# A change to a kernel

A Trainium2 kernel in raw Bass. Each change is traced through the code before it is run; then its result is given, and at the end why.

## The inputs

From the reference program:

~~~python
D_MODEL = 1024
BATCH = 1
SEQ = 128
DEPTH = 1
DEC_BATCH = 1
DEC_SEQ = 1024
PAST_LEN = 128
GRID_W = 64
D_MIX = D_MODEL
D_POOL = D_MIX // 2
D_LRU = D_MIX - D_POOL
D_IN = D_POOL + 2 * D_LRU
POOL_WINDOWS = (2, 4, 8, 16)
N_POOL_GROUPS = len(POOL_WINDOWS)
POOL_GROUP_W = D_POOL // N_POOL_GROUPS
N_LRU_HEADS = 8
LRU_HEAD_DIM = D_LRU // N_LRU_HEADS
CONV_W = 4
CONV_LEFT = CONV_W // 2
LRU_C = 8.0
N_EXPERTS = 16
EC_FACTOR = 2
D_EXPERT = 1024
N_MOD = 6
EPS = 1e-6
kernel_name = "hybrid_pool_rglru_ec_diffusion_step"
_drawn_inputs = setup_inputs
def setup_inputs(seed: int = 0) -> dict:
    key = jax.random.key(seed)
    ks = jax.random.split(key, 32)
    f32 = jnp.float32
    nrm = lambda k, shape, s: jax.random.normal(k, shape, f32) * s
    u = jax.random.uniform(ks[20], (DEPTH, 2, D_LRU), f32, 0.9, 0.999)
    sig = u ** (1.0 / LRU_C)
    lam = jnp.log(sig) - jnp.log1p(-sig)
    return {
        'x_prompt': nrm(ks[0], (BATCH, SEQ, D_MODEL), 1.0),
        'x_sample': nrm(ks[1], (DEC_BATCH, DEC_SEQ, D_MODEL), 1.0),
        'state_rglru': nrm(ks[2], (DEC_BATCH, DEPTH, 2, D_LRU), 0.5),
        'c': nrm(ks[3], (DEC_BATCH, D_MODEL), 1.0),
        'c_ctx': nrm(ks[4], (D_MODEL,), 1.0),
        'w_mod': nrm(ks[5], (DEPTH, D_MODEL, N_MOD * D_MODEL), 0.5 * D_MODEL ** -0.5),
        'b_mod': nrm(ks[6], (DEPTH, N_MOD * D_MODEL), 0.01),
        'g_norm_mix': 1.0 + nrm(ks[7], (DEPTH, D_MODEL), 0.02),
        'g_norm_ffn': 1.0 + nrm(ks[8], (DEPTH, D_MODEL), 0.02),
        'w_in': nrm(ks[9], (DEPTH, D_MODEL, D_IN), D_MODEL ** -0.5),
        'w_pool': nrm(ks[10], (DEPTH, N_POOL_GROUPS, POOL_GROUP_W, POOL_GROUP_W), POOL_GROUP_W ** -0.5),
        'pool_scale': 0.5 + nrm(ks[11], (DEPTH, D_POOL), 0.1),
        'w_conv': nrm(ks[12], (DEPTH, CONV_W, D_LRU), CONV_W ** -0.5),
        'b_conv': nrm(ks[13], (DEPTH, D_LRU), 0.01),
        'w_gate_a': nrm(ks[14], (DEPTH, 2, N_LRU_HEADS, LRU_HEAD_DIM, LRU_HEAD_DIM), LRU_HEAD_DIM ** -0.5),
        'b_gate_a': nrm(ks[15], (DEPTH, 2, N_LRU_HEADS, LRU_HEAD_DIM), 0.01),
        'w_gate_x': nrm(ks[16], (DEPTH, 2, N_LRU_HEADS, LRU_HEAD_DIM, LRU_HEAD_DIM), LRU_HEAD_DIM ** -0.5),
        'b_gate_x': nrm(ks[17], (DEPTH, 2, N_LRU_HEADS, LRU_HEAD_DIM), 0.01),
        'lru_lambda': lam,
        'w_out': nrm(ks[18], (DEPTH, D_MIX, D_MODEL), D_MIX ** -0.5),
        'w_router': nrm(ks[19], (DEPTH, D_MODEL, N_EXPERTS), D_MODEL ** -0.5),
        'w_exp_gate': nrm(ks[21], (DEPTH, N_EXPERTS, D_MODEL, D_EXPERT), D_MODEL ** -0.5),
        'w_exp_up': nrm(ks[22], (DEPTH, N_EXPERTS, D_MODEL, D_EXPERT), D_MODEL ** -0.5),
        'w_exp_down': nrm(ks[23], (DEPTH, N_EXPERTS, D_EXPERT, D_MODEL), D_EXPERT ** -0.5),
        'g_final': 1.0 + nrm(ks[24], (D_MODEL,), 0.02),
    }
def setup_inputs(seed=0):
    import zlib
    import numpy as np
    out = dict(_drawn_inputs(seed))
    spreads = {}
    factors = {'state_rglru': 2.879,
     'g_norm_mix': 5.114,
     'g_norm_ffn': 8.0,
     'pool_scale': 2.851,
     'b_gate_a': 8.0,
     'b_gate_x': 8.0,
     'g_final': 2.857}
    for name, (base, spread) in spreads.items():
        noise = np.random.default_rng([zlib.crc32(name.encode()), seed]).standard_normal(out[name].shape)
        drawn = base * np.exp(spread * noise) if base else spread * noise
        out[name] = __import__('jax').numpy.asarray(drawn.astype(out[name].dtype))
    for name, factor in factors.items():
        out[name] = (out[name] * factor).astype(out[name].dtype)
    return out
~~~

## The kernel

This version passes the check below. Parts that the changes do not touch are left out, as marked.

~~~python
from contextlib import ExitStack
import numpy as np
import concourse.bass as bass
from concourse import mybir
D = 1024
P = 128
KC = D // P
N_LAT, N_CTX = 1024, 128
T = N_LAT + N_CTX
NT = T // P
CTX_TILE = NT - 1
SEG = T // 3
# ... lines 13 to 17 left out
LC = 4
CONV_W = 4
NE, CAP_L, CAP_C = 16, 128, 16
CAP = CAP_L + CAP_C
# ... lines 22 to 25 left out
TILES_A = 4
# ... lines 27 to 29 left out
_at = 0
for _name, _n in (("b_mod", 48), ("g_mix", 8), ("g_ffn", 8), ("c", 8), ("c_ctx", 8), ("pool_scale", 4),
                  ("w_conv", 16), ("b_conv", 4), ("b_gate_a", 8), ("b_gate_x", 8), ("lam", 8)):
    ROWS[_name] = (_at, _at + _n)
    _at += _n
assert _at == P
SHIFT1, SCALE1, GATE1, SHIFT2, SCALE2, GATE2 = (8 * i for i in range(6))
NMOD1, NMOD2 = 8, 16
# ... lines 38 to 44 stand in the diff
    AX = mybir.AxisListType
    order = [("x", k) for k in range(KC)]
    order += [("M", 0), ("L", 0), ("M", 1), ("M", 2), ("L", 1), ("M", 3), ("G", 0, 0, 0), ("G", 0, 0, 1),
              ("P", 3), ("M", 4), ("G", 0, 1, 0), ("G", 0, 1, 1), ("P", 2), ("M", 5), ("G", 1, 0, 0), ("G", 1, 0, 1),
              ("L", 2), ("M", 6), ("G", 1, 1, 0), ("G", 1, 1, 1), ("L", 3), ("M", 7), ("G", 2, 0, 0), ("G", 2, 0, 1),
              ("P", 1), ("M", 8), ("G", 2, 1, 0), ("G", 2, 1, 1), ("P", 0), ("M", 9), ("G", 3, 0, 0), ("G", 3, 0, 1),
              ("E", 0), ("M", 10), ("G", 3, 1, 0), ("G", 3, 1, 1), ("E", 1), ("M", 11), ("E", 2), ("M", 12),
              ("M", 13), ("E", 3), ("M", 14), ("M", 15)]
# ... lines 53 to 57 left out
    units = [("mod", u) for u in range(NMOD1)]
    for j in order:
        if j[0] == "M":
            units.append(("mod", NMOD1 + j[1]))
# ... lines 62 to 74 left out
    y_rows = nc.dram_tensor("y_rows", [T, D], f32).ap()
    ctx = ExitStack()
    phase1, phase2, moe = ExitStack(), ExitStack(), ExitStack()
    def sb(name, shape, dt=f32, stack=ctx):
        return stack.enter_context(nc.sbuf_tensor(name, shape, dt))
    def sem(name):
        return ctx.enter_context(nc.semaphore(name))
    with ctx:
        ps = ctx.enter_context(nc.psum_tensor("ps", [P, 8, 512], f32))
# ... lines 84 to 86 left out
        assert slot(OUT0) == 0 and slot(MOE0) == D // UW
        raw = sb("raw", [P, RAW, KC, UW])
        ident = sb("ident", [P, P])
# ... lines 90 to 93 left out
        mod = sb("mod", [P, 48, 2])
# ... lines 95 to 100 left out
        sumsq = sb("sumsq", [P, 4, NT])
        rstd = sb("rstd", [P, 4, NT])
        w_r = sb("w_r", [P, KC, NE])
        logit_max = sb("logit_max", [P, NT])
        prob_sum = sb("prob_sum", [P, NT])
        prob_inv = sb("prob_inv", [P, NT])
        probs = sb("probs", [P, NT, NE])
        g_lat, i_lat = sb("g_lat", [CAP_L, NE]), sb("i_lat", [CAP_L, NE], u32)
# ... lines 109 to 116 stand in the diff
        h_t = sb("h_t", [P, KC, T], stack=phase1)
        h_flat = h_t[:, :, :].rearrange("p k t -> p (k t)")
        bc = h_flat[:, 0:6 * D].rearrange("p (v s d) -> p v s d", v=3, s=2)
        g2 = h_flat[:, 7 * D:9 * D].rearrange("p (s d) -> p s d", s=2)
        x_in_stack = ExitStack()
        x_in = sb("x_in", [P, NT, D], stack=x_in_stack)
        junk0 = sb("junk0", [P, D], stack=x_in_stack)
        rows_in = sb("rows_in", [P, P], stack=x_in_stack)
# ... lines 125 to 155 left out
        top_a, top_ai, top_af = sb("top_a", [NE, CAP_L], stack=phase2), sb("top_ai", [NE, CAP_L], u32, stack=phase2), sb("top_af", [NE, CAP_L], stack=phase2)
        top_b, top_bi = sb("top_b", [NE, CAP_L], stack=phase2), sb("top_bi", [NE, CAP_L], u32, stack=phase2)
        rev_b, rev_bf = sb("rev_b", [NE, CAP_L], stack=phase2), sb("rev_bf", [NE, CAP_L], stack=phase2)
        pair, pair_d = sb("pair", [CAP_L, 4, NE], stack=phase2), sb("pair_d", [CAP_L, 2, NE], stack=phase2)
        top_c, top_ci, top_cf = sb("top_c", [NE, CAP_C], stack=phase2), sb("top_ci", [NE, CAP_C], u32, stack=phase2), sb("top_cf", [NE, CAP_C], stack=phase2)
        phase2.close()
        phase1.close()
        split = sb("split", [P, SPLIT, 2, KC, UW], f32r, stack=moe)
        sb("g2_kept", [P, 2 * D], stack=moe)
        x_l = sb("x_l", [CAP_L, D], stack=moe)
        x_c = sb("x_c", [CAP_C, D], stack=moe)
        xt = sb("xt", [P, KC, 2, CAP], f32r, stack=moe)
        gate_f = sb("gate_f", [P, 2, 2, CAP], stack=moe)
        gate_s = sb("gate_s", [P, 2, 2, CAP], stack=moe)
        up_f = sb("up_f", [P, 2, CAP], stack=moe)
        hid_f = sb("hid_f", [P, 2, 2, CAP], stack=moe)
        hid = sb("hid", [P, KC, 2, CAP], f32r, stack=moe)
# ... lines 173 to 178 stand in the diff
        loaded = [sem(f"unit_loaded_{i}") for i in range(RAW)]
        rows_loaded, ident_loaded = sem("rows_loaded"), sem("ident_loaded")
        x_loaded = [sem(f"x_loaded_{t}") for t in range(NT)]
        small_loaded = sem("small_loaded")
        res_loaded = [sem(f"res_loaded_{i}") for i in range(2)]
        ones_ready = sem("ones_ready")
        vecs_turned, vecs_ready, silu_ready = sem("vecs_turned"), sem("vecs_ready"), sem("silu_ready")
# ... lines 186 to 202 left out
        max_ready, exp_ready, probs_ready = sem("max_ready"), sem("exp_ready"), sem("probs_ready")
        probs_turned, aff_ready = sem("probs_turned"), sem("aff_ready")
        top_ready, top_turned, routed = sem("top_ready"), sem("top_turned"), sem("routed")
        gi_ready, gathered, x_turned, xt_hi, xt_lo = (sem("gather_index_ready"), sem("gathered"), sem("x_turned"),
                                                      sem("xt_hi"), sem("xt_lo"))
        xt_c_hi, xt_c_lo = sem("xt_c_hi"), sem("xt_c_lo")
        hi_done, lo_done, unit_done = sem("hi_done"), sem("lo_done"), sem("unit_done")
# ... lines 210 to 215 stand in the diff
        g_fin_loaded = sem("g_fin_loaded")
        rows_back, sum_ready = sem("rows_back"), sem("sum_ready")
# ... lines 218 to 224 stand in the diff
        LAG = 3
        def vec(name):
            a, b = ROWS[name]
            return vecs[:, a:b]
        def stream(t):
            return 1 if t == CTX_TILE else 0
        def unit_source(kind, u):
            w = {"mod": w_mod, "in": w_in, "out": w_out}[kind]
# ... lines 233 to 238 left out
        def out_tile(t):
            return y_prompt[0, :, :] if t == CTX_TILE else y_sample[0, t * P:(t + 1) * P, :]
        TILES = list(range(NT - 1)) + [CTX_TILE]
# ... lines 242 to 249 left out
        def _(sp):
            def wait_used(n):
                kind, u = units[n]
                if kind == "mod" and u < NMOD1:
                    sp.wait_ge(mods_done, u + 1)
                elif kind == "mod":
# ... lines 256 to 279 left out
            def load_expert(e, j):
                kind, k = ("gu"[j % 2], j // 2) if j < 8 else ("d", j - 8)
                first = not isinstance(e, int)
                w = EXPERTS[kind]
                src = w[0, bass.ds(e, 1), :, k * UW:(k + 1) * UW] if first else w[0, e:e + 1, :, k * UW:(k + 1) * UW]
# ... lines 285 to 300 left out
            for t in range(NT + 4):
                if t < NT:
                    if t % 2 == 0:
                        sp.wait_ge(lo_done, (NE - 1) * UPE + (UPE - RAW) + t // 2 + 1)
                    sp.dma_start(y_end(t), y_rows[t * P:(t + 1) * P, :]).then_inc(y_loaded[t], 16)
# ... lines 306 to 312 left out
        def _(act):
# ... lines 314 to 318 left out
            act.dma_start(ident[:, :], identity).then_inc(ident_loaded, 16)
# ... lines 320 to 337 left out
            def bank_parts(j, dst):
                for n in range(3):
                    yield ps[:, 3 * (j % 2) + n, 0:SEG], dst[:, n * SEG:(n + 1) * SEG]
            for job in order:
# ... lines 342 to 345 left out
                if kind == "x":
# ... lines 347 to 349 left out
                    for n, (a, b, s) in enumerate(((0, 512, 0), (512, N_LAT, 0), (N_LAT, T, 1))):
                        last_i = act.activation(h_t[:, k, a:b], ps[:, 3 * (j % 2) + n, 0:b - a], ACT.Identity,
                                                scale=scale_a[:, k, s:s + 1], bias=mod[:, SHIFT1 + k, s:s + 1])
# ... lines 353 to 378 left out
                elif kind == "E":
# ... lines 380 to 384 left out
                    for src, dst in bank_parts(j, gelu):
                        last_i = act.activation(dst, src, ACT.Gelu_apprx_tanh)
                    last_i.then_inc(job_read, 1)
                elif kind == "G":
# ... lines 389 to 391 left out
                    if ax == 0:
# ... lines 393 to 395 left out
                        for src, dst in bank_parts(j, r_a):
                            last_i = act.activation(dst, src, ACT.Sigmoid, bias=vec("b_gate_a")[:, m:m + 1])
                        last_i.then_inc(job_read, 1)
                    else:
                        act.wait_ge(job_done, j + 1)
                        for src, dst in bank_parts(j, i_b):
                            last_i = act.activation(dst, src, ACT.Sigmoid, bias=vec("b_gate_x")[:, m:m + 1])
# ... lines 403 to 408 left out
                elif kind == "O":
                    act.wait_ge(job_done, j + 1)
                    for src, dst in bank_parts(j, y_t[:, k, :]):
                        last_i = act.activation(dst, src, ACT.Copy, scale=vec("pool_scale")[:, k:k + 1])
                    last_i.then_inc(job_read, 1)
            for q in range(16):
                v, s, h = q // 4, q // 2 % 2, q % 2
                dst = bc[:, v, s, :] if v < 3 else g2[:, s, :]
                act.wait_ge(rows_spread, q + 1)
                act.activation(dst[:, 512 * h:512 * h + 512], ps[:, 6 + q % 2, :], ACT.Copy).then_inc(rows_kept, 1)
# ... lines 419 to 461 left out
            def split_high(e, j):
# ... lines 463 to 465 left out
                if not (isinstance(e, int) and e == 0 and j < SPLIT):
                    act.wait_ge(unit_done, m + (1 - SPLIT))
                act.activation(split[:, j % SPLIT, 0, :, :], raw[:, slot(MOE0 + j), :, :], ACT.Copy).then_inc(hi_done, 1)
            def hidden_high(e, k):
                act.wait_ge(mul_done, e * 4 + (k + 1))
                if not (isinstance(e, int) and e == 0):
                    act.wait_ge(unit_done, e * UPE)
                act.activation(hid[:, 2 * k:2 * k + 2, 0, :], hid_f[:, k % 2, :, :], ACT.Copy).then_inc(hid_hi, 1)
            def after_product(e, j):
                if j < 8 and j % 2 == 0:
                    k = j // 2
                    act.wait_ge(psum_read, e * UPE + (j + 1))
                    if not (isinstance(e, int) and e == 0 and k < 2):
                        act.wait_ge(mul_done, e * 4 + (k - 1))
                    act.activation(gate_s[:, k % 2, :, :], gate_f[:, k % 2, :, :], ACT.Silu).then_inc(silu_done, 1)
# ... lines 481 to 484 left out
            def input_high(e):
                act.wait_ge(x_turned, e + 1)
                act.activation(xt[:, :, 0, CAP_L:CAP], ps[:, 0, 0:KC * CAP_C].rearrange("p (k n) -> p k n", k=KC),
                               ACT.Copy).then_inc(xt_c_hi, 1)
                for h in range(2):
                    last_i = act.activation(xt[:, 4 * h:4 * h + 4, 0, 0:CAP_L],
# ... lines 491 to 523 left out
            act.activation(junk2[0:CAP_C, :], x_c[:, :], ACT.Square, accum_out=sumsq[0:CAP_C, 3, 1:2]).then_inc(sq4_ready, 1)
        @block.gpsimd
        def _(pool):
# ... lines 527 to 534 left out
            def root(norm, t, ready, done, n=P):
                pool.wait_ge(ready, t + 1)
                x = rstd[0:n, norm, t:t + 1]
                link(pool.tensor_scalar(x, sumsq[0:n, norm, t:t + 1], 1.0 / D, EPS, ALU.mult, ALU.add))
# ... lines 539 to 545 left out
            pool.memset(tall[:, :, :], 0.0).then_inc(pool_step, 1)
            steps[0] += 4
            pool.wait_ge(pool_step, steps[0])
            for ax, w in enumerate((w_gate_a, w_gate_x)):
                for h in range(2):
                    src = w[0].rearrange("r (k h) i j -> h i r k j", h=2)[h]
                    for r in range(2):
                        pool.dma_start(w_gates[64 * h:64 * h + 64, ax, r, :, 64 * h:64 * h + 64], src[:, r, :, :])\
# ... lines 554 to 559 stand in the diff
                spans, a, b = [], 0, size
                for s in range(g, -1, -1):
                    spans.insert(0, (a, b))
                    h = max(1, 2 ** (s - 1))
                    a, b = a - h, b + h
                src = first
                for s, (a, b) in enumerate(spans):
                    left, right = (1, 0) if s == 0 else (2 ** (s - 1), 2 ** (s - 1))
                    dst = final if s == g else take(middle[s % 2], a, b)
                    link(pool.tensor_tensor(dst, take(src, a - left, b - left), take(src, a + right, b + right), ALU.add))
# ... lines 570 to 587 left out
            pool.dma_start(new_state[0, 0].rearrange("r (k n) -> (r k) n", n=P), st_rows[:, :])\
                .then_inc(state_stored, 16)
            for s in range(NT):
                t = TILES[s]
                pool.wait_ge(x1_ready, s + 1)
                pool.dma_start(y_rows[t * P:(t + 1) * P, :], x1[:, s % 2, :]).then_inc(y_stored[s % 2], 16)
# ... lines 594 to 600 left out
            pool.wait_ge(routed, 5)
            def pause(before):
                if not (isinstance(before, int) and before == 0):
                    pool.wait_ge(paused, before)
                pool.tensor_tensor(spare[:, 1:2], spare[:, 0:1], spare[:, 0:1], ALU.add).then_inc(paused, 1)
            def gather(e, paused_before):
                if not (isinstance(e, int) and e == 0):
                    pool.wait_ge(x_turned, e)
                pool.wait_ge(gi_ready, e + 1)
                pause(paused_before)
                pool.indirect_dma_start(x_l[:, :], None, h_rows, bass.IndirectOffsetOnAxis(ap=gi_lat[:, :], axis=0))\
                    .then_inc(gathered, 16)
                pool.indirect_dma_start(x_c[:, :], None, h_rows, bass.IndirectOffsetOnAxis(ap=gi_ctx[:, :], axis=0))\
                    .then_inc(gathered, 16)
            def scatter(e, paused_before):
                pool.wait_ge(out_scaled, e + 1)
# ... lines 617 to 623 stand in the diff
            gather(1, 1)
            with pool.Fori(1, NE - 1) as e:
                scatter(e - 1, 2 * e)
                gather(e + 1, 2 * e + 1)
            scatter(NE - 2, 2 * NE - 2)
            pool.wait_ge(x_turned, NE)
            pause(2 * NE - 1)
            pool.indirect_dma_start(x_l[:, :], None, y_rows, bass.IndirectOffsetOnAxis(ap=gi_lat[:, :], axis=0))\
                .then_inc(rows_back, 16)
            pool.indirect_dma_start(x_c[:, :], None, y_rows, bass.IndirectOffsetOnAxis(ap=gi_ctx[:, :], axis=0))\
# ... lines 634 to 637 left out
            root(3, 1, sq4_ready, rstd4_ready, CAP_C)
# ... lines 639 to 641 left out
            pool.indirect_dma_start(y_sample[0], bass.IndirectOffsetOnAxis(ap=gi_lat[:, :], axis=0), x_l[:, :], None)\
# ... lines 643 to 645 left out
            pool.indirect_dma_start(y_prompt[0], bass.IndirectOffsetOnAxis(ap=last_ctx[:, :], axis=0), x_c[:, :], None)\
                .then_inc(last_stored, 16)
        @block.vector
        def _(dve):
# ... lines 650 to 659 left out
            for t in range(NT):
                dve.wait_ge(rstd_ready, t + 1)
                dve.tensor_scalar(x_in[:, t, :], x_in[:, t, :], rstd[:, 0, t:t + 1], None, ALU.mult).then_inc(xn_ready, 1)
            dve.wait_ge(lam_act, 1)
            dve.tensor_scalar(lam_t[:, 2, :], lam_t[:, 1, :], 1.0, None, ALU.add).then_inc(lam_dve, 1)
            dve.wait_ge(lam_dve, 1)
            link(dve.tensor_scalar(lam_t[:, 4, :], lam_t[:, 2, :], -1.0, None, ALU.add))
            link(dve.tensor_scalar(lam_t[:, 5, :], lam_t[:, 4, :], 0.0, None, ALU.is_equal))
            link(dve.tensor_tensor(lam_t[:, 4, :], lam_t[:, 4, :], lam_t[:, 5, :], ALU.add))
            link(dve.reciprocal(lam_t[:, 4, :], lam_t[:, 4, :]))
            dve.wait_ge(lam_act, 2)
            link(dve.tensor_tensor(lam_t[:, 3, :], lam_t[:, 3, :], lam_t[:, 5, :], ALU.add))
            link(dve.tensor_tensor(lam_t[:, 3, :], lam_t[:, 3, :], lam_t[:, 4, :], ALU.mult))
            link(dve.tensor_tensor(lam_t[:, 3, :], lam_t[:, 3, :], lam_t[:, 1, :], ALU.mult))
            link(dve.tensor_scalar(lam_t[:, 0, :], vec("lam"), -1.0, 0.0, ALU.mult, ALU.max))
            link(dve.tensor_tensor(lam_t[:, 0, :], lam_t[:, 0, :], lam_t[:, 3, :], ALU.add))
            link(dve.tensor_scalar(rate[:, 0, :], lam_t[:, 0, :], 4.0, None, ALU.mult))
            dve.tensor_scalar(rate[:, 1, :], lam_t[:, 0, :], -8.0, None, ALU.mult).then_inc(rate_ready, 1)
            def add_bias(a, b):
                v = vecs[:, a:b].unsqueeze(2).broadcast_to([P, b - a, 2])
                link(dve.tensor_tensor(mod[:, a:b, :], ps[:, 6, 2 * a:2 * b].rearrange("p (k s) -> p k s", s=2), v, ALU.add))
            def one_plus_scale(a, g):
                return dve.scalar_tensor_tensor(out=scale_a[:, :, :], in0=mod[:, a:a + KC, :], scalar=1.0,
                                                in1=vec(g).unsqueeze(2).broadcast_to([P, KC, 2]),
                                                op0=ALU.add, op1=ALU.mult)
# ... lines 685 to 691 left out
            def conv(k):
# ... lines 693 to 696 left out
                for o, a, n in SEQS:
                    u = up[:, o - 2:o - 2 + n]
                    link(dve.tensor_scalar(xc[:, k % 2, a:a + n], u, vecs[:, w0 + k:w0 + k + 1],
                                           vec("b_conv")[:, k:k + 1], ALU.mult, ALU.add))
                for tap in range(1, CONV_W):
                    for i, (o, a, n) in enumerate(SEQS):
                        u = up[:, o - 2 + tap:o - 2 + tap + n]
                        ins = dve.scalar_tensor_tensor(out=xc[:, k % 2, a:a + n], in0=u,
                                                       scalar=vecs[:, w0 + LC * tap + k:w0 + LC * tap + k + 1],
                                                       in1=xc[:, k % 2, a:a + n], op0=ALU.mult, op1=ALU.add)
# ... lines 707 to 710 left out
            def scan(k, r):
# ... lines 712 to 714 left out
                link(dve.tensor_tensor(i_b[:, :], i_b[:, :], xc[:, k % 2, :], ALU.mult))
                link(dve.scalar_tensor_tensor(out=tau[:, :], in0=r_a[:, :], scalar=1.0, in1=tau[:, :],
                                              op0=ALU.add, op1=ALU.mult))
                link(dve.tensor_tensor(i_b[:, :], i_b[:, :], tau[:, :], ALU.mult))
                dst = y_t[:, LC + k, :] if r == 0 else tau[:, :]
                for n, (a, b) in enumerate(((0, N_LAT), (N_LAT, T))):
# ... lines 721 to 724 left out
                    link(dve.tensor_tensor_scan(run(dst), run(r_a[:, :]), run(i_b[:, :]), start, ALU.mult, ALU.add))
                end = T - 1 if r == 0 else N_LAT
                link(dve.tensor_copy(st_out[:, m:m + 1], dst[:, end:end + 1]))
                if r == 1:
                    dve.tensor_tensor(y_t[:, LC + k, :], y_t[:, LC + k, :], tau[:, :], ALU.add).then_inc(scan_done, 1)
# ... lines 730 to 732 left out
            def pooling(g):
                q = POOL_ORDER.index(g)
                dve.wait_ge(small_loaded, SMALL)
# ... lines 736 to 738 left out
                by_col = inv[:, g, 0:GRID_W].unsqueeze(1).broadcast_to([P, GRID_H, GRID_W])
                by_row = inv[:, g, GRID_W:GRID_W + GRID_H].unsqueeze(2).broadcast_to([P, GRID_H, GRID_W])
                link(dve.tensor_tensor(d, s, by_col, ALU.mult))
                link(dve.tensor_tensor(d, d, by_row, ALU.mult))
                link(dve.tensor_tensor(d, d, pad_l[:, q % 2, :, PAD:PAD + GRID_W], ALU.subtract))
                dc = y_t[:, g, N_LAT:T]
                link(dve.tensor_tensor(dc, box_c[g % 2][:, PAD:PAD + N_CTX], inv[:, g, GRID_W + GRID_H:NI], ALU.mult))
                dve.tensor_tensor(dc, dc, pad_c[:, q % 2, PAD:PAD + N_CTX], ALU.subtract).then_inc(pooled, 1)
            def gated(k):
                dve.wait_ge(job_read, JOB[("E", k)] + 1)
                dve.tensor_tensor(y_t[:, LC + k, :], y_t[:, LC + k, :], gelu[:, 0:T], ALU.mult).then_inc(gelu_used, 1)
            def modulate(u):
                n = UNIT[("mod", NMOD1 + u)]
# ... lines 752 to 754 left out
                for k in range(KC):
                    for s in range(2):
                        w, dst = raw[:, slot(n), k, :], part[:, u % 2, s, :]
                        if k == 0:
                            ins = dve.tensor_scalar(dst, w, silu_c[:, k, s:s + 1], None, ALU.mult)
                        else:
                            dve.wait_ge(dve_step, steps[0] - 1)
                            ins = dve.scalar_tensor_tensor(out=dst, in0=w, scalar=silu_c[:, k, s:s + 1], in1=dst,
                                                           op0=ALU.mult, op1=ALU.add)
# ... lines 764 to 824 left out
            for q in range(16):
                v, s, h = q // 4, q // 2 % 2, q % 2
                src = (mod[:, GATE1:GATE1 + KC, s], scale_a[:, :, s], mod[:, SHIFT2:SHIFT2 + KC, s],
                       mod[:, GATE2:GATE2 + KC, s])[v]
                if q >= 2:
                    dve.wait_ge(rows_spread, q - 1)
                dve.tensor_tensor(box[q % 2][:, PH * GRID_W - 512:].rearrange("p (k n) -> p k n", k=4),
                                  ident[:, :].unsqueeze(1).broadcast_to([P, 4, P]),
                                  src[:, 4 * h:4 * h + 4].unsqueeze(2).broadcast_to([P, 4, P]), ALU.mult)\
# ... lines 834 to 848 left out
            ROUNDS = CAP_L // 8
# ... lines 850 to 857 left out
            def softmax_max(t):
                dve.wait_ge(logits_done, t + 1)
                dve.tensor_reduce(logit_max[:, t:t + 1], ps[:, 6, 0:NE], AX.X, ALU.max, negate=True).then_inc(max_ready, 1)
            def softmax_rows(t):
                dve.wait_ge(exp_ready, t + 1)
                link(dve.reciprocal(prob_inv[:, t:t + 1], prob_sum[:, t:t + 1]))
                dve.tensor_scalar(probs[:, t, :], probs[:, t, :], prob_inv[:, t:t + 1], None, ALU.mult)\
                   .then_inc(probs_ready, 1)
            def affinities(t):
                dve.wait_ge(probs_turned, t + 1)
                a = TILES[t] * P
                dst = (aff_c[:, :] if TILES[t] == CTX_TILE else aff_a[:, a:a + P] if TILES[t] < TILES_A else
                       aff_b[:, a - TILES_A * P:a - TILES_A * P + P])
                dve.tensor_copy(dst, ps[0:NE, 7, 0:P]).then_inc(aff_ready, 1)
                dve.wait_ge(aff_ready, t + 1)
            for s in range(NT + 1):
                if s < NT:
# ... lines 875 to 881 left out
                    dve.tensor_tensor(x1[:, s % 2, :], ps[:, b:b + 2, :].rearrange("p b n -> p (b n)"),
                                      bc[:, 0, stream(t), :], ALU.mult).then_inc(mix_read, 1)
                    dve.wait_ge(mix_read, s + 1)
                    dve.tensor_tensor(x1[:, s % 2, :], x1[:, s % 2, :], x_res[:, s % 2, :], ALU.add).then_inc(x1_ready, 1)
# ... lines 886 to 891 left out
                if s < NT:
                    dve.wait_ge(xn2_ready, s + 1)
                    link(dve.tensor_tensor(hn2[:, s % 2, :], hn2[:, s % 2, :], bc[:, 1, stream(t), :], ALU.mult))
                    dve.tensor_tensor(hn2[:, s % 2, :], hn2[:, s % 2, :], bc[:, 2, stream(t), :], ALU.add)\
# ... lines 896 to 903 left out
            for n in range(CAP_C // 8):
                top_round(aff_c[:, :], [w[:, 0:N_CTX] for w in aff_w], top_c, top_ci, n, CAP_C // 8)
# ... lines 906 to 908 left out
            dve.tensor_scalar(rev_bf[:, :], rev_bf[:, :], float(TILES_A * P), None, ALU.add).then_inc(top_ready, 1)
            link(dve.tensor_copy(top_cf[:, :], top_ci[:, :]))
            dve.tensor_scalar(top_cf[:, :], top_cf[:, :], float(N_LAT), None, ALU.add).then_inc(top_ready, 1)
            dve.wait_ge(top_turned, 6)
            link(dve.tensor_copy(pair[:, :, :], ps[:, 4, 0:4 * NE].rearrange("p (n e) -> p n e", n=4)))
            dve.tensor_tensor(g_lat[:, :], pair[:, 0, :], pair[:, 2, :], ALU.max).then_inc(routed, 1)
            dve.tensor_tensor(pair_d[:, 0, :], pair[:, 0, :], pair[:, 2, :], ALU.is_ge).then_inc(dve_step, 1)
            dve.tensor_tensor(pair_d[:, 1, :], pair[:, 1, :], pair[:, 3, :], ALU.subtract).then_inc(dve_step, 1)
            steps[0] += 2
            dve.wait_ge(dve_step, steps[0])
            link(dve.tensor_tensor(pair_d[:, 0, :], pair_d[:, 0, :], pair_d[:, 1, :], ALU.mult))
            link(dve.tensor_tensor(pair_d[:, 0, :], pair_d[:, 0, :], pair[:, 3, :], ALU.add))
            dve.tensor_copy(i_lat[:, :], pair_d[:, 0, :]).then_inc(routed, 1)
            dve.tensor_copy(g_ctx[:, :], ps[0:CAP_C, 5, 0:NE]).then_inc(routed, 1)
# ... lines 923 to 928 stand in the diff
            def gather_index(e):
                dve.wait_ge(routed, 5)
                dve.tensor_copy(gi_lat[:, :], column(i_lat, e))
                dve.tensor_copy(gi_ctx[:, :], column(i_ctx, e)).then_inc(gi_ready, 1)
            def split_low(e, j):
                dve.wait_ge(hi_done, e * UPE + (j + 1))
                dve.tensor_tensor(split[:, j % SPLIT, 1, :, :], raw[:, slot(MOE0 + j), :, :],
                                  split[:, j % SPLIT, 0, :, :].bitcast(f32), ALU.subtract).then_inc(lo_done, 1)
            def hidden_low(e, k):
                dve.wait_ge(hid_hi, e * 4 + (k + 1))
                dve.tensor_tensor(hid[:, 2 * k:2 * k + 2, 1, :], hid_f[:, k % 2, :, :],
                                  hid[:, 2 * k:2 * k + 2, 0, :].bitcast(f32), ALU.subtract).then_inc(hid_lo, 1)
            def after_product(e, j):
                if j < 8 and j % 2 and j > 1:
                    hidden_low(e, j // 2 - 1)
                if j < 8 and j % 2 and not (isinstance(e, int) and e == 0 and j == 1):
                    dve.wait_ge(mul_done, e * 4 + j // 2)
                k = j // 2 if j < 8 else j - 8
                dst = down[:, 2 * k:2 * k + 2, :] if j >= 8 else up_f[:, :, :] if j % 2 else gate_f[:, k % 2, :, :]
                b = 2 * (j % 3)
                dve.wait_ge(unit_done, e * UPE + (j + 1))
                dve.tensor_reduce(dst, ps[:, b:b + 2, 0:2 * CAP].rearrange("p c (h n) -> p c n h", h=2), AX.X, ALU.add)\
                   .then_inc(psum_read, 1)
                if j < 8 and j % 2:
                    dve.wait_ge(silu_done, e * 4 + (k + 1))
                    dve.wait_ge(psum_read, e * UPE + (j + 1))
                    dve.tensor_tensor(hid_f[:, k % 2, :, :], up_f[:, :, :], gate_s[:, k % 2, :, :], ALU.mult)\
                       .then_inc(mul_done, 1)
                    if k == 3:
                        hidden_low(e, 3)
            def input_c_low(e):
                dve.wait_ge(xt_c_hi, e + 1)
                dve.tensor_tensor(xt[:, :, 1, CAP_L:CAP], ps[:, 0, 0:KC * CAP_C].rearrange("p (k n) -> p k n", k=KC),
                                  xt[:, :, 0, CAP_L:CAP].bitcast(f32), ALU.subtract).then_inc(xt_c_lo, 1)
            def input_low(e):
                dve.wait_ge(xt_hi, e + 1)
                for h in range(2):
                    ins = dve.tensor_tensor(xt[:, 4 * h:4 * h + 4, 1, 0:CAP_L],
                                            ps[:, 6 + h, :].rearrange("p (k n) -> p k n", k=4),
# ... lines 968 to 985 stand in the diff
                    ins = dve.scalar_tensor_tensor(out=o_l[:, a:b], in0=ps[:, 6 + h, :], scalar=sg_lat[:, 0:1],
                                                   in1=g2[:, 0, a:b], op0=ALU.mult, op1=ALU.mult)
                ins.then_inc(out_scaled, 1)
            def expert(e, is_first, is_last):
                for j in range(UPE):
                    if j == 1 and not is_last:
                        gather_index(e + 1)
                    if j == 1 and not is_first:
# ... lines 994 to 1008 left out
                    if is_last and j >= END_STEP + 1:
                        last_norm(j - END_STEP - 1)
            def last_norm(t):
                dve.wait_ge(g_fin_loaded, 16)
                dve.wait_ge(rstd3_ready, t + 1)
                dve.scalar_tensor_tensor(out=y_end(t), in0=y_end(t), scalar=rstd[:, 2, t:t + 1], in1=g_fin[:, :],
                                         op0=ALU.mult, op1=ALU.mult).then_inc(end_ready, 1)
# ... lines 1016 to 1021 stand in the diff
            with dve.Fori(1, NE - 1) as e:
                expert(e, False, False)
            expert(NE - 1, False, True)
            for j in range(UPE - LAG, UPE):
                after_product(NE - 1, j)
                for t in range(2 * j - 15, min(2 * j - 13, NT - 1)):
                    last_norm(t)
# ... lines 1029 to 1033 left out
            dve.tensor_tensor(x_l[:, :], x_l[:, :], o_l[:, :], ALU.add).then_inc(sum_ready, 1)
            dve.tensor_tensor(x_c[:, :], x_c[:, :], o_c[:, :], ALU.add).then_inc(sum_ready, 1)
            dve.wait_ge(sum_ready, 2)
            dve.wait_ge(rstd4_ready, 1)
            dve.scalar_tensor_tensor(out=x_l[:, :], in0=x_l[:, :], scalar=rstd[:, 3, 0:1], in1=g_fin[:, :],
                                     op0=ALU.mult, op1=ALU.mult).then_inc(last_ready, 1)
            dve.wait_ge(rstd4_ready, 2)
            dve.scalar_tensor_tensor(out=x_c[:, :], in0=x_c[:, :], scalar=rstd[0:CAP_C, 3, 1:2], in1=g_fin[0:CAP_C, :],
                                     op0=ALU.mult, op1=ALU.mult).then_inc(last_ready, 1)
        @block.tensor
        def _(pe):
            pe.wait_ge(ident_loaded, 16)
            pe.wait_ge(rows_loaded, 16 * (len(ROWS) + 1))
            pe.transpose(ps[:, 7, 0:P], rows_in[:, :], ident[:, :]).then_inc(vecs_turned, 1)
            pe.transpose(ps[:, 7, P:P + 8], rows_st[:, :], ident[0:8, 0:8]).then_inc(vecs_turned, 1)
            pe.wait_ge(silu_ready, 1)
            for u in range(NMOD1):
                n = UNIT[("mod", u)]
# ... lines 1052 to 1056 left out
            for ch in range(2 * NMOD1):
                pe.wait_ge(mod_rows_ready, ch // 4 + 1)
                ins = pe.transpose(ps[:, 6, 2 * ch:2 * ch + 2], mod_rows[:, ch * P:(ch + 1) * P], ident[0:2, 0:2])
# ... lines 1060 to 1068 left out
            for job in order:
# ... lines 1070 to 1081 left out
                if kind == "x":
                    if k == 0:
                        pe.wait_ge(xn_ready, NT)
                    for t in range(NT):
                        ins = pe.transpose(ps[:, b + t // 4, (t % 4) * P:(t % 4 + 1) * P], x_in[:, t, k * P:(k + 1) * P],
                                           ident[:, :])
# ... lines 1088 to 1099 left out
                elif kind == "G":
                    _, k, r, ax = job
                    pe.wait_ge(small_loaded, SMALL)
# ... lines 1103 to 1115 left out
            pe.transpose(ps[0:8, 7, 0:P], st_out[:, :], ident[:, :]).then_inc(state_turned, 1)
# ... lines 1117 to 1137 left out
            for s in range(NT + 2):
# ... lines 1139 to 1148 left out
                if 0 <= s - 2 < NT:
# ... lines 1150 to 1153 left out
                    pe.transpose(ps[0:NE, 7, 0:P], probs[:, t, :], ident[:, :]).then_inc(probs_turned, 1)
                if 0 <= s - 1 < NT:
# ... lines 1156 to 1159 left out
                    for k in range(KC):
                        ins = pe.transpose(ps[:, 4 + k // 4, (k % 4) * P:(k % 4 + 1) * P], hn2[:, t % 2, k * P:(k + 1) * P],
                                           ident[:, :])
# ... lines 1163 to 1168 left out
                    if t >= 1:
                        pe.wait_ge(exp_ready, t)
                    for k in range(KC):
                        ins = pe.matmul(ps[:, 6, 0:NE], hn2_t[:, t % 2, k, :], w_r[:, k, :],
                                        start=(k == 0), stop=(k == KC - 1))
                    ins.then_inc(logits_done, 1)
            pe.wait_ge(top_ready, 4)
            for n, best in enumerate((top_a, top_af, rev_b, rev_bf)):
# ... lines 1177 to 1182 stand in the diff
                    pe.wait_ge(psum_read, e * UPE - 5)
                    if not (isinstance(e, int) and e == 1):
                        pe.wait_ge(out_scaled, e - 1)
                for k in range(KC):
                    pe.transpose(ps[:, 6 + k // 4, (k % 4) * P:(k % 4 + 1) * P], x_l[:, k * P:(k + 1) * P], ident[:, :])
                for k in range(KC):
                    ins = pe.transpose(ps[:, 0, k * CAP_C:(k + 1) * CAP_C], x_c[:, k * P:(k + 1) * P],
                                       ident[0:CAP_C, 0:CAP_C])
                ins.then_inc(x_turned, 1)
            def turn_rows(e):
                pe.wait_ge(psum_read, e * UPE + UPE)
                if isinstance(e, int) and e == NE - 1:
                    pe.wait_ge(out_scaled, e)
                else:
# ... lines 1197 to 1205 stand in the diff
                some = not (isinstance(e, int) and e == 0)
                if some or j >= 3:
                    pe.wait_ge(psum_read, e * UPE + (j - 2))
                if j == 0:
                    pe.wait_ge(xt_lo, e + 1)
                if j == 2 and some:
                    pe.wait_ge(ctx_scaled, e)
# ... lines 1213 to 1217 left out
                for i in range(2):
                    out = ps[:, 2 * (j % 3) + i, :]
                    for c in range(KC):
                        if j == 8 and i == 0 and c == KC - 2:
                            pe.wait_ge(hid_lo, e * 4 + 4)
                        pe.matmul(out[:, 0:2 * CAP], split[:, j % SPLIT, 0, c, i * P:(i + 1) * P],
                                  src[:, c, :, :].rearrange("p h n -> p (h n)"), start=(c == 0), stop=False)
                        ins = pe.matmul(out[:, 0:CAP], split[:, j % SPLIT, 1, c, i * P:(i + 1) * P], src[:, c, 0, :],
# ... lines 1226 to 1234 left out
            pe.wait_ge(routed, 5)
# ... lines 1236 to 1244 left out
_OUTS = [((1, N_CTX, D), "float32"), ((1, N_LAT, D), "float32"), ((1, 1, 2, LC * P), "float32")]
def window_counts():
    out = np.zeros((NG, GRID_W + GRID_H + N_CTX), np.float32)
    for g in range(NG):
        w, at = 2 ** (g + 1), 0
        for n in (GRID_W, GRID_H, N_CTX):
            t = np.arange(n)
            count = np.minimum(t + w - w // 2, n) - np.maximum(t - w // 2, 0)
            out[g, at:at + n] = 1.0 / count
            at += n
    return out
def kernel(**inputs):
    import concourse.bacc as _bacc
    from concourse import mybir as _mybir
# ... lines 1259 to 1265 stand in the diff
        args.append(nc.dram_tensor(f"in_{name}_dram", a.shape, _mybir.dt.from_np(a.dtype), kind="ExternalInput").ap())
    for i, (shape, dtype) in enumerate(_OUTS):
        args.append(nc.dram_tensor(f"out_{i}_dram", shape, _mybir.dt.from_np(np.dtype(dtype)),
                                   kind="ExternalOutput").ap())
    hybrid_step_kernel(nc, *args)
    r = _run(nc, [arrays], core_ids=[0])
    return tuple(r.results[0][f"out_{i}_dram"] for i in range(len(_OUTS)))
~~~

## The check

Each version is built for the chip and then run in the instruction-level simulator with its race detector on. The run must end, and the outputs must be finite and agree with the reference within bounds. A version can fail by a data race, a semaphore race, a deadlock, NaN or inf, wrong values, a read of memory that it has not written, or a refusal by the build. The simulator fills memory that was never written with NaN and refuses most reads of bytes that still belong to an earlier tile.

## Change 1, to the kernel above

~~~diff
--- before.py
+++ after.py
@@ -38,7 +38,7 @@
 def hybrid_step_kernel(nc, x_prompt, x_sample, state_rglru, c, c_ctx, w_mod, b_mod, g_norm_mix, g_norm_ffn,
                        w_in, w_pool, pool_scale, w_conv, b_conv, w_gate_a, b_gate_a, w_gate_x, b_gate_x,
                        lru_lambda, w_out, w_router, w_exp_gate, w_exp_up, w_exp_down, g_final,
-                       identity, inv_count, y_prompt, y_sample, new_state):
+                       identity, inv_count, chunk_numbers, y_prompt, y_sample, new_state):
     f32, f32r, u32 = mybir.dt.float32, mybir.dt.float32r, mybir.dt.uint32
     ACT = mybir.ActivationFunctionType
     ALU = mybir.AluOpType
@@ -109,8 +109,14 @@
         g_ctx, i_ctx = sb("g_ctx", [CAP_C, NE]), sb("i_ctx", [CAP_C, NE], u32)
         last_ctx = sb("last_ctx", [CAP_C, 1], u32)
         gi_lat, gi_ctx = sb("gi_lat", [CAP_L, 1], u32), sb("gi_ctx", [CAP_C, 1], u32)
-        si_lat, si_ctx = sb("si_lat", [CAP_L, 1], u32), sb("si_ctx", [CAP_C, 1], u32)
-        sg_lat, sg_ctx = sb("sg_lat", [CAP_L, 1]), sb("sg_ctx", [CAP_C, 1])
+        si_lat, si_ctx = sb("si_lat", [CAP_L, 1], u32), sb("si_ctx", [P, 1], u32)
+        sg_lat, sg_ctx = sb("sg_lat", [CAP_L, 1]), sb("sg_ctx", [P, 1])
+        assert KC * CAP_C == P
+        chunk_no = sb("chunk_no", [P, 1])
+        spread = sb("spread", [CAP_C, P])
+        row_data = sb("row_data", [CAP_C, 2 * NE])
+        g_part, i_part = sb("g_part", [P, NE]), sb("i_part", [P, NE], u32)
+        g2_cols, g2_part = sb("g2_cols", [P, P]), sb("g2_part", [P, P])
         with ExitStack() as over:
             y_lo = sb("y_lo", [P, KC, T], f32r, stack=over)
         y_t = sb("y_t", [P, KC, T], stack=phase1)
@@ -173,6 +179,7 @@
         down = sb("down", [P, KC, CAP], stack=moe)
         o_l = sb("o_l", [CAP_L, D], stack=moe)
         o_c = sb("o_c", [CAP_C, D], stack=moe)
+        o_part = sb("o_part", [P, P], stack=moe)
         junk2 = sb("junk2", [P, D], stack=moe)
         g_fin = sb("g_fin", [P, D], stack=moe)
         moe.close()
@@ -210,6 +217,7 @@
         psum_read, silu_done, mul_done = sem("psum_read"), sem("silu_done"), sem("mul_done")
         hid_hi, hid_lo = sem("hid_hi"), sem("hid_lo")
         rows_turned, out_scaled, scattered = sem("rows_turned"), sem("out_scaled"), sem("scattered")
+        rows_copied, parts_spread = sem("rows_copied"), sem("parts_spread")
         si_ready, ctx_scaled = sem("scatter_index_ready"), sem("ctx_scaled")
         paused = sem("paused")
         y_loaded = [sem(f"y_loaded_{t}") for t in range(NT)]
@@ -218,7 +226,7 @@
         sq4_ready, rstd4_ready, last_ready, last_stored = (sem("sq4_ready"), sem("rstd4_ready"), sem("last_ready"),
                                                            sem("last_stored"))
         sq3_ready, rstd3_ready, end_ready, stored = sem("sq3_ready"), sem("rstd3_ready"), sem("end_ready"), sem("stored")
-        SMALL = 16 * 11
+        SMALL = 16 * 12
         END_STEP = 8
         def tile(s):
             return slice(TILES[s] * P, (TILES[s] + 1) * P)
@@ -554,6 +562,7 @@
                             .then_inc(small_loaded, 16)
             pool.dma_start(w_p[:, :, :], w_pool[0].rearrange("g c d -> c g d")).then_inc(small_loaded, 16)
             pool.dma_start(inv[:, :, :], inv_count.partition_broadcast(P)).then_inc(small_loaded, 16)
+            pool.dma_start(chunk_no[:, :], chunk_numbers).then_inc(small_loaded, 16)
             pool.dma_start(w_r[:, :, :], w_router[0].rearrange("(k p) e -> p k e", p=P)).then_inc(small_loaded, 16)
             pool.nop().then_inc(pads_ready, 1)
             def doubling(g, first, middle, final, take, size):
@@ -617,7 +626,8 @@
                 pause(paused_before)
                 pool.indirect_dma_start(y_rows, bass.IndirectOffsetOnAxis(ap=si_lat[:, :], axis=0), o_l[:, :], None,
                                         compute_op=ALU.add).then_inc(scattered, 16)
-                pool.indirect_dma_start(y_rows, bass.IndirectOffsetOnAxis(ap=si_ctx[:, :], axis=0), o_c[:, :], None,
+                pool.indirect_dma_start(y_rows.rearrange("t (k n) -> (t k) n", n=P),
+                                        bass.IndirectOffsetOnAxis(ap=si_ctx[:, :], axis=0), o_part[:, :], None,
                                         compute_op=ALU.add).then_inc(scattered, 16)
                 pool.wait_ge(scattered, e * 32 + 32)
             gather(0, 0)
@@ -923,6 +933,11 @@
             dve.tensor_copy(i_ctx[:, :], ps[0:CAP_C, 5, NE:2 * NE]).then_inc(routed, 1)
             dve.tensor_scalar(last_ctx[:, :], ps[0:CAP_C, 5, 2 * NE - 1:2 * NE], -float(N_LAT), None, ALU.add)\
                .then_inc(routed, 1)
+            dve.tensor_copy(row_data[:, :], ps[0:CAP_C, 5, 0:2 * NE]).then_inc(rows_copied, 1)
+            dve.tensor_copy(spread[:, :].rearrange("p (k n) -> p k n", n=CAP_C),
+                            ident[0:CAP_C, 0:CAP_C].unsqueeze(1).broadcast_to([CAP_C, KC, CAP_C])).then_inc(rows_copied, 1)
+            dve.tensor_copy(g2_cols[:, :].rearrange("p (k n) -> p k n", n=CAP_C),
+                            mod[:, GATE2:GATE2 + KC, 1].unsqueeze(2).broadcast_to([P, KC, CAP_C])).then_inc(rows_copied, 1)
             dve.wait_ge(routed, 5)
             def column(x, e):
                 return x[:, e:e + 1] if isinstance(e, int) else x[:, bass.ds(e, 1)]
@@ -968,18 +983,22 @@
                                             xt[:, 4 * h:4 * h + 4, 0, 0:CAP_L].bitcast(f32), ALU.subtract)
                 ins.then_inc(xt_lo, 1)
             def scatter_index(e):
-                dve.wait_ge(routed, 5)
+                dve.wait_ge(routed, 8)
                 dve.tensor_copy(si_lat[:, :], column(i_lat, e))
-                dve.tensor_copy(si_ctx[:, :], column(i_ctx, e))
+                dve.tensor_copy(si_ctx[:, :], column(i_part, e))
                 dve.tensor_copy(sg_lat[:, :], column(g_lat, e))
-                dve.tensor_copy(sg_ctx[:, :], column(g_ctx, e)).then_inc(si_ready, 1)
+                dve.tensor_copy(sg_ctx[:, :], column(g_part, e)).then_inc(si_ready, 1)
             def scale_rows(e):
                 dve.wait_ge(si_ready, e + 1)
                 dve.wait_ge(rows_turned, e + 1)
-                for h in range(2):
-                    a, b = 512 * h, 512 * h + 512
-                    ins = dve.scalar_tensor_tensor(out=o_c[:, a:b], in0=ps[0:CAP_C, 4 + h, :], scalar=sg_ctx[:, 0:1],
-                                                   in1=g2[0:CAP_C, 1, a:b], op0=ALU.mult, op1=ALU.mult)
+                if isinstance(e, int) and e == NE - 1:
+                    for h in range(2):
+                        a, b = 512 * h, 512 * h + 512
+                        ins = dve.scalar_tensor_tensor(out=o_c[:, a:b], in0=ps[0:CAP_C, 4 + h, :], scalar=g_ctx[:, e:e + 1],
+                                                       in1=g2[0:CAP_C, 1, a:b], op0=ALU.mult, op1=ALU.mult)
+                else:
+                    ins = dve.scalar_tensor_tensor(out=o_part[:, :], in0=ps[:, 4, 0:P], scalar=sg_ctx[:, 0:1],
+                                                   in1=g2_part[:, :], op0=ALU.mult, op1=ALU.mult)
                 ins.then_inc(ctx_scaled, 1)
                 for h in range(2):
                     a, b = 512 * h, 512 * h + 512
@@ -1016,6 +1035,11 @@
             gather_index(0)
             for j in range(LAG):
                 split_low(0, j)
+            dve.wait_ge(parts_spread, 2)
+            dve.tensor_copy(g_part[:, :], ps[:, 4, 0:NE]).then_inc(routed, 1)
+            dve.tensor_scalar(i_part[:, :], ps[:, 4, NE:2 * NE], float(KC), chunk_no[:, 0:1], ALU.mult, ALU.add)\
+               .then_inc(routed, 1)
+            dve.tensor_copy(g2_part[:, :], ps[:, 5, 0:P]).then_inc(routed, 1)
             input_c_low(0)
             input_low(0)
             expert(0, True, False)
@@ -1177,6 +1201,10 @@
                 pe.transpose(ps[:, 4, n * NE:(n + 1) * NE], best[:, :], ident[0:NE, 0:NE]).then_inc(top_turned, 1)
             for n, best in enumerate((top_c, top_cf)):
                 pe.transpose(ps[0:CAP_C, 5, n * NE:(n + 1) * NE], best[:, :], ident[0:NE, 0:NE]).then_inc(top_turned, 1)
+            pe.wait_ge(routed, 5)
+            pe.wait_ge(rows_copied, 3)
+            pe.matmul(ps[:, 4, 0:2 * NE], spread[:, :], row_data[:, :], start=True, stop=True).then_inc(parts_spread, 1)
+            pe.transpose(ps[:, 5, 0:P], g2_cols[:, :], ident[:, :]).then_inc(parts_spread, 1)
             def turn_input(e):
                 pe.wait_ge(gathered, e * 32 + 32)
                 if not (isinstance(e, int) and e == 0):
@@ -1197,9 +1225,12 @@
                     pe.wait_ge(xt_lo, e + 2)
                 for k in range(KC):
                     pe.transpose(ps[:, 6 + k // 4, (k % 4) * P:(k % 4 + 1) * P], down[:, k, 0:CAP_L], ident[:, :])
-                for k in range(KC):
-                    ins = pe.transpose(ps[0:CAP_C, 4 + k // 4, (k % 4) * P:(k % 4 + 1) * P], down[:, k, CAP_L:CAP],
-                                       ident[:, :])
+                if isinstance(e, int) and e == NE - 1:
+                    for k in range(KC):
+                        ins = pe.transpose(ps[0:CAP_C, 4 + k // 4, (k % 4) * P:(k % 4 + 1) * P], down[:, k, CAP_L:CAP],
+                                           ident[:, :])
+                else:
+                    ins = pe.transpose(ps[:, 4, 0:P], down[:, :, CAP_L:CAP], ident[:, :])
                 ins.then_inc(rows_turned, 1)
             def product(e, j, is_last):
                 pe.wait_ge(lo_done, e * UPE + (j + 1))
@@ -1259,7 +1290,8 @@
     from concourse.bass_utils import run_bass_kernel_spmd as _run
     nc = _bacc.Bacc("TRN2", target_bir_lowering=False, num_devices=1)
     arrays, args = {}, []
-    consts = {"identity": np.eye(P, dtype=np.float32), "inv_count": window_counts()}
+    consts = {"identity": np.eye(P, dtype=np.float32), "inv_count": window_counts(),
+              "chunk_numbers": np.repeat(np.arange(KC, dtype=np.float32), CAP_C).reshape(P, 1)}
     for name in _INS + list(consts):
         a = np.ascontiguousarray(inputs[name] if name in inputs else consts[name])
         arrays[f"in_{name}_dram"] = a
~~~

### Trace

1. The hunks in order.
 - Signature: `chunk_numbers` added after `inv_count`.
 - SBUF: `si_ctx`, `sg_ctx` become [P,1]; new `chunk_no`, `spread`, `row_data`, `g_part`, `i_part`, `g2_cols`, `g2_part`; `o_part` in `moe`.
 - Semaphores `rows_copied`, `parts_spread`; `SMALL` 11 to 12 DMAs.
 - Pool: a `chunk_no` load; context scatter uses `o_part` on a [T*8,128] view of `y_rows`.
 - Vector: three copies, `scatter_index` waits `routed` 8, `scale_rows` branches on the last expert, three part copies before `input_c_low(0)`.
 - Tensor: one matmul into bank 4, one transpose into bank 5; `turn_rows` branches.
 - Host: the constant array.

2. Arguments and load count. `consts` yields identity, inv_count, chunk_numbers, the order of the signature. The gate loads give 2*2*2 = 8, then `w_p`, `inv`, `w_r`: 11. With `chunk_no` there are 12, so `SMALL` = 192. The printed waiters use `SMALL`, and the full count means every load landed. Vector passes that wait in `pooling`, long before `i_part` reads `chunk_no`.

3. Space. New permanent bytes per partition: 4 + 512 + 128 + 64 + 64 + 512 + 512 = 1796, plus 512 for `o_part`. The total cannot be formed, since lines 84-86 and 125-155 are left out. Does the shift break `g2_kept` over `g2`? `y_t` and `split` both start at the same moved base. `g2` lies 9216 + 7168 = 16384 floats past it, and `split` is SPLIT*2*8*UW floats; neither changes. `o_part` comes after `g2_kept`, so only `junk2` and `g_fin` move, by 512 bytes. The lines that load `g_fin` are left out.

4. First copies on Vector. `row_data` reads bank 5 columns 0:32 after `top_turned` 6, so all six transposes are complete. `spread[c, k*16+n]` = ident[c,n]. `g2_cols[d, k*16+n]` = mod[d, 40+k, 1]; slice 40:48 fits the 48. `mod` and `ident` were already used by this engine in the `q` loop for the same operands. These are ordinary SBUF or PSUM reads and SBUF writes.

5. Could Tensor overwrite banks 4 and 5 while Vector reads them? Bank 4 is read by the `pair` copy, which is linked before `g_lat` increments `routed`. Bank 5 is read by `g_ctx`, `i_ctx`, `last_ctx` (`routed` 3 to 5) and `row_data` (`rows_copied` 1). Tensor waits for `routed` 5 and `rows_copied` 3 before the matmul. `rows_copied` 3 also covers the writes of `spread` and `g2_cols`. Closed by those two waits.

6. Values. The matmul has K = 16, M = 128, N = 32: out[k*16+n, c] = row_data[n, c], each sum a single value times 1 plus zeros in fp32. `start=True` clears the bank's bits, and one instruction forms the group. `i_part` = 8*i + chunk. Host repeat gives chunk number p//16 = k. The largest value is 1151*8+7 = 9215, under 2^24, so the conversion and later u32 copy are exact. `g_part` holds the gate of row n. The transpose gives g2_part[k*16+n, d] = mod[d, 40+k, 1], the context gate of column k*128+d.

7. Deadlock at the spread? Vector issues `gather_index(0)` and `split_low(0,0..2)`, then waits `parts_spread` 2. Tensor needs only `routed` 5 and `rows_copied` 3, both issued earlier by Vector. The three low splits need `hi_done` from ScalarE, whose expert 0 splits with j < SPLIT skip `unit_done`. SPLIT is 4 by the equality in step 3, so j = 0..2 are free. No cycle appears.

8. When is bank 4 next written? Product j uses banks 2*(j%3) and the next; j = 2 takes 4 and 5. For e = 0, j = 2 the `psum_read` wait is skipped, since `some` is false and j < 3, and `lo_done` 3 comes before the part copies. Does anything hold it? Product(0,0) waits `xt_lo` 1, whose increment stands in `input_low(0)`, issued on Vector after all three part copies. Vector is strict FIFO by the Trainium skill's PSUM page, and Tensor's product 2 follows product 0. So the reads of banks 4 and 5 are over. The `turn_input(0)` transposes touch banks 0, 6, 7.

9. `routed` now reaches 8. Can a wait for 5 be met by the wrong increments? Increments 6 to 8 follow `parts_spread` 2, which itself needs `routed` 5. All come from Vector in order. `scatter_index` waits for 8, which covers the same-engine reads of `g_part` and `i_part`. `g2_part` and `sg_ctx` are covered by the later `si_ready` wait.

10. `turn_rows`. `pe.transpose(ps[:, 4, 0:P], down[:, :, CAP_L:CAP], ident[:, :])`: the input has free dims [8 step 144][16 step 1], 128 columns in all. Column k*16+n lands on partition k*16+n, and d runs along the free axis. Partition comes from dim 0 with later dims as element steps, which the Trainium skill's SBUF page allows. Might the builder want a two-dimensional input? No printed transpose has three dims, and no line shows a check against it; this remains the open uncertainty. Bank 4 is free by `psum_read` e*12+12.

11. `scale_rows`. For e = 0: out [128,128] = ps bank 4 * sg_ctx * g2_part, one PSUM tensor input. Then `ctx_scaled` rises, and product(e+1, 2) waits `ctx_scaled` e+1 before reusing bank 4. A middle trip, e = 7 by register, takes the else branch on both engines; e = 14 is an int in `expert(15)`, still the else. e = 15 takes the old form on both, with `g_ctx` directly, 16 rows and `o_c`, which `x_c + o_c` reads at the end. The branches agree.

12. The scatter. View row t*8+k is columns k*128.. of token t, matching index 8*i+k and data row `o_part[k*16+n]`. A context expert picks 16 distinct rows, so 128 distinct destinations in one DMA; the Trainium skill requires that for accumulate. Pool waits `out_scaled` e+1, incremented after `o_part` on Vector. It then waits `scattered` e*32+32; two DMAs of 16 each keep that count. Reuse of `o_part` and `si_ctx` by the next expert depends on left-out lines 994-1008, at the place where `o_c` and the old `si_ctx` stood.

13. Weighing. No count, index or ordering fault was found. The riskiest new access is the reuse of banks 4 and 5 by product(0,2), closed by `xt_lo` at product(0,0). The remaining doubts are the three-dimensional transpose operand and the unsummed SBUF. A pass is expected.

Verdict before the run: it passes the check (chance of passing: 80 in 100).

### Result

The version was refused by the build.

~~~text
AssertionError: matmul: the stationary operand (lhsT) lowers to [[1152, 128], [144, 8], [1, 16]], which must be a [K, M] pattern with exactly one free dimension (got 3 dims including the partition dim); slice or rearrange lhsT so its free dims merge (the compiler back end: "RHS AP can only have one free dimension")
  line 1067, in hybrid_step_kernel: @block.tensor
  line 1270, in _: expert(e, False, False)
  line 1263, in expert: turn_rows(e - 1)
  line 1233, in turn_rows: ins = pe.transpose(ps[:, 4, 0:P], down[:, :, CAP_L:CAP], ident[:, :])
~~~

## Trying a fix

Step 10 left exactly this operand open; the build settles it. [1152, 128] is `down`'s partition dim, and [144, 8], [1, 16] its `CAP_L:CAP` slice, unmergeable because 144 is not 16. The repair must store the context columns contiguously; a separate `down_c` needs no index change.

~~~diff
--- before.py
+++ after.py
@@ -177,5 +177,6 @@
         hid_f = sb("hid_f", [P, 2, 2, CAP], stack=moe)
         hid = sb("hid", [P, KC, 2, CAP], f32r, stack=moe)
-        down = sb("down", [P, KC, CAP], stack=moe)
+        down = sb("down", [P, KC, CAP_L], stack=moe)
+        down_c = sb("down_c", [P, KC, CAP_C], stack=moe)
         o_l = sb("o_l", [CAP_L, D], stack=moe)
         o_c = sb("o_c", [CAP_C, D], stack=moe)
@@ -960,8 +961,13 @@
                     dve.wait_ge(mul_done, e * 4 + j // 2)
                 k = j // 2 if j < 8 else j - 8
-                dst = down[:, 2 * k:2 * k + 2, :] if j >= 8 else up_f[:, :, :] if j % 2 else gate_f[:, k % 2, :, :]
                 b = 2 * (j % 3)
+                src = ps[:, b:b + 2, 0:2 * CAP].rearrange("p c (h n) -> p c n h", h=2)
                 dve.wait_ge(unit_done, e * UPE + (j + 1))
-                dve.tensor_reduce(dst, ps[:, b:b + 2, 0:2 * CAP].rearrange("p c (h n) -> p c n h", h=2), AX.X, ALU.add)\
+                if j >= 8:
+                    dve.tensor_reduce(down[:, 2 * k:2 * k + 2, :], src[:, :, 0:CAP_L, :], AX.X, ALU.add)
+                    dst, src = down_c[:, 2 * k:2 * k + 2, :], src[:, :, CAP_L:CAP, :]
+                else:
+                    dst = up_f[:, :, :] if j % 2 else gate_f[:, k % 2, :, :]
+                dve.tensor_reduce(dst, src, AX.X, ALU.add)\
                    .then_inc(psum_read, 1)
                 if j < 8 and j % 2:
@@ -1228,8 +1234,8 @@
                 if isinstance(e, int) and e == NE - 1:
                     for k in range(KC):
-                        ins = pe.transpose(ps[0:CAP_C, 4 + k // 4, (k % 4) * P:(k % 4 + 1) * P], down[:, k, CAP_L:CAP],
+                        ins = pe.transpose(ps[0:CAP_C, 4 + k // 4, (k % 4) * P:(k % 4 + 1) * P], down_c[:, k, :],
                                            ident[:, :])
                 else:
-                    ins = pe.transpose(ps[:, 4, 0:P], down[:, :, CAP_L:CAP], ident[:, :])
+                    ins = pe.transpose(ps[:, 4, 0:P], down_c[:, :, :].rearrange("p k n -> p (k n)"), ident[:, :])
                 ins.then_inc(rows_turned, 1)
             def product(e, j, is_last):
~~~

`down_c` merges into one free dim of 128 columns in the same k*16+n order, so `g_part`, `i_part` and `g2_part` still match. 128 + 16 columns keep the space total. The second reduce carries the one `psum_read` increment, as `input_low` signals two writes with one. Left-out uses of `down`, and faults the early refusal hid, such as reuse of `o_part`, remain the risk. Chance of passing: 85 in 100.

The patched version passed the check.

The pass confirms that the one-dimension operand is accepted and that both reduces, `down_c` and the new scatter give right values together; no hunk ran alone, and the patched version was not run on a chip. The patch cures the fault for the check, giving up the single reduce per down product. "Must store the context columns contiguously" is too strong: one uniform step would also leave one free dimension.

## Why change 1 failed

In a transpose the data is the stationary operand, and by the message the builder allows it exactly one free dimension. The two free dimensions here would count as one only if the outer step equalled the inner count times the inner step. Before the change the loop took `down[:, k, CAP_L:CAP]` one k at a time, a single free dimension each.

On a chip. The build refuses this version, so no program exists and nothing reaches a chip.

The trace in hindsight. Step 10 stopped short. It worked out the shape correctly, "[8 step 144][16 step 1], 128 columns in all", and asked whether the builder wants two dimensions. It then left the question open, with "no line shows a check against it". It leaned on the SBUF page's rule that later dims are element steps, which is about addressing; the builder's limit on a stationary operand is a separate rule.

The printed code gave a hint, though no proof. The data operand of every other printed transpose, and the stationary operand of every printed matmul, has one free dim, while multi-dim patterns occur on Vector operands. The branch for the last expert still goes chunk by chunk.

Step 13 listed the operand as a doubt but ranked it below the reuse of banks 4 and 5, and its forecast of a pass was wrong. The refused version never ran that reuse; the patched version runs it and passes.

To carry over. When a change alters the stationary operand of a matmul without `perf_mode=DoubleRow`, which in a transpose is the data, write that operand as [step, count] pairs and check that its free dims merge into one (outer step equal to inner count times inner step), since the builder accepts exactly one free dimension there.
